# A change to a kernel

A Trainium2 kernel in raw Bass. Each change is traced through the code before it is run; then its result is given, and at the end why.

## The inputs

From the reference program:

~~~python
D_MODEL = 1024
BATCH = 1
SEQ = 512
DEPTH = 1
PLE_DIM = 256
HEAD_DIM = 64
D_CONF = 3 * D_MODEL // 8
D_SHORT = 3 * D_MODEL // 8
D_POOL = D_MODEL - D_CONF - D_SHORT
D_IN = 2 * D_CONF + 3 * D_SHORT + D_POOL
IN_SPLITS = tuple(int(v) for v in np.cumsum([D_CONF, D_CONF, D_SHORT, D_SHORT, D_SHORT]))
CONF_KERNEL = 31
SHORT_KERNEL = 3
POOL_WINDOWS = (2, 4, 8, 16)
N_POOL_GROUPS = len(POOL_WINDOWS)
POOL_GROUP = D_POOL // N_POOL_GROUPS
N_EXPERTS = 32
TOP_K = 4
D_EXPERT = D_MODEL
SWIGLU_LIMIT = 7.0
SWIGLU_ALPHA = 1.702
MOE_BLOCK = 128
LN_EPS = 1e-5
DEEPNORM_ALPHA = float((2 * DEPTH) ** 0.25)
DEEPNORM_BETA = float((8 * DEPTH) ** -0.25)
CTX_LEN = 256
GRID_W = 64
CHUNK = 64
EPS = 1e-6
A_HEADS = 8
A_DK = 128
A_DV = 128
A_CONV = 3
B_HEADS = 8
B_DK = 128
B_DV = 128
P_HEADS = 8
P_NKEYS = 128
P_EXPERTS = P_NKEYS * P_NKEYS
P_TOPK = 16
P_DQ = 128
P_BLOCK = 128
A_QKV = A_HEADS * (2 * A_DK + A_DV)
A_GATE = A_HEADS * A_DV
A_AB = 4 * A_HEADS
def setup_inputs(seed=0):
    out = dict(first_inputs(seed))
    for name, value in second_inputs(seed + 1).items():
        if name != "x":
            out[name + "_2"] = value
    return out
def setup_inputs(seed=0):
    import zlib
    import numpy as np
    out = dict(_drawn_inputs(seed))
    spreads = {}
    factors = {'conv_a_b': 3.426,
     'ln_a_b': 4.742,
     'router_b': 3.22,
     'b_gate_up': 8.0,
     'b_down': 6.585,
     'ln2_b': 2.712,
     'ctx_2': 6.857,
     'c_ctx_2': 8.0,
     'b_ada_2': 4.49,
     'norm1_w_2': 8.0,
     'a_log_2': 3.041,
     'gdn_norm_w_2': 8.0,
     'lb_logits_2': 8.0,
     'hg_norm_w_2': 8.0,
     'norm2_w_2': 8.0,
     'w_query_2': 8.0,
     'sub_keys_2': 8.0,
     'expert_u_2': 8.0,
     'expert_v_2': 8.0,
     'final_norm_w_2': 2.96}
    for name, (base, spread) in spreads.items():
        noise = np.random.default_rng([zlib.crc32(name.encode()), seed]).standard_normal(out[name].shape)
        drawn = base * np.exp(spread * noise) if base else spread * noise
        out[name] = __import__('jax').numpy.asarray(drawn.astype(out[name].dtype))
    for name, factor in factors.items():
        out[name] = (out[name] * factor).astype(out[name].dtype)
    return out
~~~

## The kernel

This version passes the check below. Parts that the changes do not touch are left out, as marked.

~~~python
from contextlib import ExitStack
import concourse.bass as bass
import numpy as np
from concourse import mybir
F32 = mybir.dt.float32
F32R = mybir.dt.float32r
U32 = mybir.dt.uint32
I32 = mybir.dt.int32
ACT = mybir.ActivationFunctionType
ALU = mybir.AluOpType
AX = mybir.AxisListType
P = 128
# ... lines 13 to 20 left out
class Order:
    def __init__(self, eng, sem):
        self.eng, self.sem = eng, sem
# ... lines 24 to 30 left out
    def link(self, ins):
        self.eng.wait_ge(self.sem, self.mark(ins))
def rounds(eng, n, body, *orders):
# ... lines 34 to 39 left out
    if n > 1:
        with eng.Fori(1, n) as i:
# ... lines 42 to 50 left out
def need(eng, sem, value):
    if not isinstance(value, int) or value > 0:
        eng.wait_ge(sem, value)
def high_part(eng, high, x):
    return eng.tensor_copy(high, x)
# ... lines 56 to 74 left out
    def sem(self, name):
        self.sems.append(self.nc.alloc_semaphore(f"{self.phase}_{name}"))
        return self.sems[-1]
    def block(self):
        return self.ctx.enter_context(self.nc.Block())
class Projection:
# ... lines 81 to 94 left out
    def loads(self, eng, after=None):
        def body(i):
            for n in range(self.SLOTS):
                need(eng, self.products, (i - 1) * self.SLOTS + n + 1)
                eng.dma_start(self.slots[:, n], self.w[i * self.SLOTS + (self.first + n)]).then_inc(self.loaded[n], 16)
                if after and not isinstance(i, int):
                    after(i - 1, n)
        rounds(eng, self.tiles // self.SLOTS, body)
# ... lines 103 to 121 left out
    def cut(self, eng):
        def body(i):
            for n in range(self.SLOTS):
                eng.wait_ge(self.loaded[n], 16 * (i + 1))
                high_part(eng, self.high[:, n], self.slots[:, n]).then_inc(self.high_made, 1)
                eng.wait_ge(self.high_made, i * self.SLOTS + n + 1)
                eng.tensor_tensor(self.low[:, n], self.slots[:, n], self.high[:, n].bitcast(F32), ALU.subtract).then_inc(self.low_made, 1)
        rounds(eng, self.tiles // self.SLOTS, body)
    def take(self, eng, copy):
        def body(i):
            for n in range(self.SLOTS):
                eng.wait_ge(self.products, i * self.SLOTS + n + 1)
                copy(i, n, self.psum[n % 2]).then_inc(self.taken, 1)
        rounds(eng, self.tiles // self.SLOTS, body)
class Marks:
    def __init__(self, sem, names):
        self.sem, self.names, self.done, self.waited = sem, names, 0, {}
# ... lines 139 to 143 left out
    def after(self, eng, name, h):
        value = h * len(self.names) + self.names.index(name) + 1
        if h >= 0 and value > self.waited.get(eng.engine, 0):
            self.waited[eng.engine] = value
            eng.wait_ge(self.sem, value)
class Steps:
    def __init__(self, sem, names):
        self.sem, self.names, self.at = sem, names, 0
# ... lines 152 to 156 left out
    def after(self, eng, name, i):
# ... lines 158 to 163 left out
        eng.wait_ge(self.sem, i * len(self.names) + count)
# ... lines 165 to 487 left out
TOP = 4
# ... lines 489 to 491 left out
def route_phase(nc, d):
    with Scope(nc, "route") as s:
# ... lines 494 to 503 left out
        before = s.sb("before", [P, P])
# ... lines 505 to 515 left out
        gates = s.sb("gates", [P, TT, TOP])
# ... lines 517 to 543 left out
        def _(v):
# ... lines 545 to 602 left out
            for t in range(TT):
                o.mark(v.tensor_scalar(gates[:, t], egate[:, t], esum[:, t:t + 1], None, ALU.mult))
            v.wait_ge(dve, o.now())
            at["gates"] = o.now()
# ... lines 607 to 617 left out
        def _(sp):
# ... lines 619 to 624 left out
            sp.wait_ge(dve, at["gates"])
            sp.dma_start(d["dest"], desti[:]).then_inc(stored, 16)
            sp.dma_start(d["gates"], gates[:]).then_inc(stored, 16)
# ... lines 628 to 707 left out
def expert_phase(nc, d):
    UNIT = 2 * D
    with Scope(nc, "moe") as s:
# ... lines 711 to 743 left out
        def spill(eng, body):
            eng.wait_ge(table_loaded, 16)
            used = eng.value_load(table[0:1, SPILL:SPILL + 1], min_val=0, max_val=SPILL - 1)
            with eng.Fori(EXPERTS, EXPERTS + SPILL) as i:
                with eng.If(i < used + EXPERTS):
                    body(i)
        def blocks(eng, first, body):
            for i in range(first, 2):
                body(i)
            with eng.Fori(2, EXPERTS) as i:
# ... lines 754 to 978 left out
        def _(v):
# ... lines 980 to 985 left out
            def low_gu(i, j):
                v.wait_ge(gu_high, 8 * i + (j + 1))
                slot = gu_slot[j]
                v.tensor_tensor(low[:, slot], raw[:, slot], high[:, slot].bitcast(F32), ALU.subtract).then_inc(gu_low, 1)
            def low_down(i, j):
                v.wait_ge(dn_high, 4 * i + (j + 1))
                slot = dn_slot[j]
                v.tensor_tensor(low[:, slot], raw[:, slot], high[:, slot].bitcast(F32), ALU.subtract).then_inc(dn_low, 1)
# ... lines 994 to 1070 left out
def combine_phase(nc, d):
    with Scope(nc, "combine") as s:
        acc = s.sb("acc", [P, TT, D])
        got = s.sb("got", [P, TT, TOP, D])
        gates = s.sb("gates", [P, TT, TOP])
# ... lines 1076 to 1102 left out
        def _(v):
# ... lines 1104 to 1109 left out
            for t in range(TT):
                v.wait_ge(gathered[t], 16 * TOP)
                for k in range(TOP):
                    o.link(v.scalar_tensor_tensor(acc[:, t], got[:, t, k], gates[:, t, k:k + 1], acc[:, t], ALU.mult, ALU.add))
# ... lines 1114 to 1134 left out
        def _(sp):
            sp.dma_start(dest[:], d["dest"]).then_inc(dest_loaded, 16)
            sp.dma_start(acc[:], d["rest"].rearrange("(t p) c -> p t c", p=P)).then_inc(rest_loaded, 16)
            sp.dma_start(gates[:], d["gates"]).then_inc(small, 16)
# ... lines 1139 to 1193 left out
HEADS = 8
# ... lines 1195 to 1294 left out
def delta_phase(nc, d):
# ... lines 1296 to 1300 left out
    with Scope(nc, "gdn") as s:
# ... lines 1302 to 1446 left out
        def _(act):
# ... lines 1448 to 1519 left out
            def gates(h):
# ... lines 1521 to 1532 left out
            for p in PERIODS:
                n, lev, ahead = p + 1, head(p), head(p + 1)
                for l in LV:
# ... lines 1536 to 1567 left out
                    if l == 2 and head(p - 1):
                        gates(p - 1)
# ... lines 1570 to 1973 left out
DENSE = 3 * P
# ... lines 1975 to 1979 left out
def scan_phase(nc, d):
# ... lines 1981 to 1987 left out
    with Scope(nc, "gla") as s:
# ... lines 1989 to 2083 left out
        def _(pool):
# ... lines 2085 to 2107 left out
            for n in range(PEER_KEYS // 4):
                pool.dma_start(d["gate_matrix"][4 * n:4 * n + 4].rearrange("m e t -> e m t"), zeros[:]).then_inc(gates_cleared, 16)
            pool.wait_ge(gates_cleared, 16 * PEER_KEYS // 4)
        @block.scalar
        def _(act):
# ... lines 2113 to 2169 left out
            def gates(h):
# ... lines 2171 to 2180 left out
            for p in PERIODS:
# ... lines 2182 to 2195 left out
                if head(p - 1):
                    gates(p - 1)
# ... lines 2198 to 2303 left out
        def _(ve):
# ... lines 2305 to 2369 left out
            def gated(h):
# ... lines 2371 to 2375 left out
            for p in PERIODS:
# ... lines 2377 to 2380 left out
                if head(p - 2):
                    gated(p - 2)
# ... lines 2383 to 2519 left out
                    if k % DC == 0:
                        pe.wait_ge(ready, c + 1)
                    one = slice(c * P, (c + 1) * P)
                    last = split_matmul(pe, bank[k % 4][:], (high[:, k % SLOTS, one], low_part[:, k % SLOTS, one]),
                                        (xh[:, c], xl[:, c]), start=c == 0, stop=c == DC - 1)
                last.then_inc(products, 1)
                if k == 2 * DC:
                    pe.wait_ge(made, 4)
                if k > 2 * DC:
                    sum_of(k - 2 * DC - 1)
            sum_of(DC - 1)
            for c in range(DC):
                pe.wait_ge(t_made, c + 1)
                last = pe.transpose(turn[c // 4][:, c % 4 * P:(c % 4 + 1) * P], t[:, c, SEQ - P:SEQ], ident[:])
                if c % 4 == 3:
                    last.then_inc(turned, 1)
        @block.scalar
        def _(act):
            def cut(k):
                act.wait_ge(w_l[k % SLOTS], 16 * (k // SLOTS + 1))
                need(act, products, k - SLOTS + 1)
                act.activation(high[:, k % SLOTS], raw[:, k % SLOTS], ACT.Copy).then_inc(w_high, 1)
            def sigmoid(n):
                act.activation(mg[:, n], mg[:, n], ACT.Sigmoid).then_inc(sigs, 1)
            cut(0)
            for c in range(DC):
                act.wait_ge(oa_l[c // 2], 16)
                act.activation(mh[:, c], oa[:, c], ACT.Copy).then_inc(oa_high, 1)
            for k in range(1, 4):
                cut(k)
            act.wait_ge(mg_l[0], 16)
            for n in range(DC):
                sigmoid(n)
            act.wait_ge(ob_l, 16)
            for n in range(DC):
                if n == 2:
                    act.wait_ge(mg_l[1], 16)
                if n > 1:
                    sigmoid(DC + n - 2)
                cut(n + 4)
                act.activation(th[:, n], ob[:, n], ACT.Copy).then_inc(ob_high, 1)
            sigmoid(2 * DC - 2)
            sigmoid(2 * DC - 1)
            for n in range(DC):
                cut(DC + n + 4)
                if n == 0:
                    act.wait_ge(products, DC)
                act.wait_ge(merged, n + 1)
                act.activation(mh[:, n], mg[:, n], ACT.Copy).then_inc(merged_high, 1)
            for n in range(DC):
                if 2 * DC + n + 4 < TILES:
                    cut(2 * DC + n + 4)
                act.wait_ge(taken, 2 * DC + n + 1)
                need(act, summed, n - 1)
                act.activation(sq[:, n % 2], x3[:, n], ACT.Square).then_inc(squared, 1)
            act.wait_ge(made, 4)
            act.wait_ge(summed, DC)
            act.activation(root[:], total[:], ACT.Ln, scale=1.0 / D, bias=eps[:]).then_inc(rooted, 1)
            act.wait_ge(rooted, 1)
            act.activation(root[:], root[:], ACT.Exp, scale=-0.5).then_inc(rooted, 1)
            for c in range(DC):
                act.wait_ge(scaled, c + 1)
                act.activation(t[:, c], t[:, c], ACT.Identity, bias=mod[:, SH2 + c, 0:1]).then_inc(t_made, 1)
                act.wait_ge(t_made, c + 1)
                act.activation(th[:, c], t[:, c], ACT.Copy).then_inc(t_high, 1)
            for n in range(2):
                act.wait_ge(turned, n + 1)
                act.activation(tok[:, n * 512:(n + 1) * 512], turn[n][:], ACT.Copy).then_inc(tok_made, 1)
            act.wait_ge(tok_made, 2)
KEYS, TOPK = 128, 16
LOW = -3e38
PEER_KEYS = 128
def peer_phase(nc, d, th, tl, tok):
    U1, PER = 12, 14
    LATER, VBASE, LAST = PER * HEADS, 2 * HEADS + PEER_KEYS, 2 * HEADS + 2 * PEER_KEYS
# ... lines 2595 to 2600 stand in the diff
        hh, hl = (s.sb(n, [P, 4, DENSE], F32R) for n in ("hidden_high", "hidden_low"))
        gel = s.sb("gelu", [P, STORES, DENSE])
        early = s.sb("early", [P, 10 * DENSE])
        shared = s.sb("shared", [P, 2 * DC * SEQ])
        top = s.sb("top", [P, TT, 2, TOPK])
        topi = s.sb("topi", [P, TT, 2, TOPK], U32)
        topf = s.sb("topf", [P, TT, 2, TOPK])
        best = s.sb("best", [P, TT, TOPK])
        besti = s.sb("besti", [P, TT, TOPK], U32)
        pos = s.sb("pos", [P, 2, TT, TOPK], U32)
        posf = s.sb("posf", [P, 2, TT, TOPK])
        negmax, esum = s.sb("negmax", [P, TT]), s.sb("esum", [P, TT])
        eg = s.sb("eg", [P, TT, TOPK])
        ramp = s.sb("ramp", [P, TOPK])
        tick, eps = s.sb("tick", [P, 1]), s.sb("eps", [P, 1])
        ident, ones = s.sb("ident", [P, P]), s.sb("ones", [P, P])
        token = s.sb("token", [P, TT])
        key1, key2, again = (s.sb(n, [P, TT, TOPK]) for n in ("key1", "key2", "again"))
        pair, gate = (s.sb(n, [P, TT, HEADS * TOPK]) for n in ("pair", "gate"))
        whole_gate = s.sb("whole_gate", [P, TD, HEADS * TOPK])
        cell = s.sb("cell", [P, TD, HEADS * TOPK], U32)
        mod, wf = s.sb("mod", [P, 6 * DC, 2]), s.sb("wf", [P, DC])
        expert = s.sb("expert", [P, HEADS * TOPK], U32)
        y = s.sb("y", [P, D])
        dots, acts = s.sb("dots", [P, HEADS * TOPK]), s.sb("acts", [P, HEADS * TOPK])
        ring = s.sb("ring", [P, RING, D])
        gated_tiles = early[:, 0:10 * DENSE].rearrange("p (a t) -> p a t", t=DENSE)
        hid, gates, prod = gated_tiles[:, 0:4], gated_tiles[:, 4:8], gated_tiles[:, 8:10]
        whole = shared[:].rearrange("p (a t) -> p a t", t=SEQ)
        keys = whole[:, 0:4].rearrange("p a t -> p (a t)").rearrange("p (h k) -> p h k", k=KEYS)
        qs = whole[:, 4:6]
        rest = whole[:, 6:8].rearrange("p a t -> p (a t)").rearrange("p (t c k) -> p t c k", t=TT, c=2)
        cand, cand2 = (whole[:, 8 + 2 * n:10 + 2 * n].rearrange("p a t -> p (a t)").rearrange("p (t k) -> p t k", t=TT) for n in range(2))
        is_at = whole[:, 12:16].rearrange("p a t -> p (a t)").rearrange("p (c k a) -> p c k a", c=2, a=TOPK)
        x3, out = whole[:, 0:DC], whole[:, DC:2 * DC]
        root = early[:, 0:SEQ]
        sq = [early[:, SEQ * (n + 1):SEQ * (n + 2)] for n in range(2)]
        bank = [s.ps(f"bank{n}", [P, SEQ]) for n in range(8)]
        score = [bank[4 + c][:].rearrange("p (t k) -> p t k", t=TT) for c in range(2)]
        unit_l = [s.sem(f"unit_loaded{n}") for n in range(4)]
        hid_stored = [s.sem(f"hidden_stored{n}") for n in range(STORES)]
        hid_l = [s.sem(f"hidden_loaded{n}") for n in range(4)]
        gates_l = [s.sem(f"gates_loaded{n}") for n in range(4)]
        names = ("keys_loaded", "made", "unit_high", "unit_low", "products", "taken",
                 "gated", "hidden_high", "hidden_low", "x3_loaded", "small_loaded", "dve_last", "squared", "summed", "rooted", "out_stored")
        (k_l, made, cut_high, cut_low, products, taken,
         gated, hid_high, hid_low, x_l, small, dve, squared, summed, rooted, stored) = (s.sem(n) for n in names)
        scattered = [s.sem(f"scattered{t}") for t in range(TD)]
        gathered = [s.sem(f"rows_gathered{n}") for n in range(RING)]
        used, acted, weighed, y_turned = (s.sem(n) for n in ("rows_used", "acted", "weighed", "y_turned"))
        R = [(t, c) for t in range(TT) for c in range(2)]
        n2 = lambda name: [f"{name}{t}{c}" for t, c in R]
        n1 = lambda name: [f"{name}{t}" for t in range(TT)]
        V = Marks(s.sem("dve_steps"), ["t0"] + n2("m") + ["t1"] + n2("i") + n2("r") + ["t2"] + n2("n") + ["t3"] + n2("j") + n1("cand") + ["t4"] + n1("bm")
                  + ["t5"] + n1("bi") + n1("br") + ["t6"] + n1("bn") + ["t7"] + n1("bj")
                  + ["negmax", "pos0", "pos1", "posf", "topf"] + [f"{n}{c}" for c in range(2) for n in ("is", "at", "e")]
                  + ["pair", "inv", "cell", "expert", "gates"])
        D2 = Marks(s.sem("dve_doubles"), [f"{n}{t}" for t in range(TD) for n in ("same", "their", "sum")] + ["whole"])
        A = Marks(s.sem("act_steps"), n1("exp"))
        T = Marks(s.sem("pe_steps"), ["scores"])
        block = s.block()
        at = {}
        flat = lambda a: a.rearrange("p c e -> p (c e)")
        is_query = lambda k: k < LATER and k % PER < 2
        u_tile = lambda k: k // PER * U1 + k % PER - 2 if k < LATER else U1 * HEADS + k - LATER
        head = lambda h: slice(h * TOPK, (h + 1) * TOPK)
        place_v = lambda j: EARLY + j + min((j + 1) // 2, HEADS * TOPK - EARLY)
        place_u = lambda j: j if j < EARLY else place_v(2 * (j - EARLY)) + 1
        beside_u = lambda k: min(max(2 * (k - VBASE + BESIDE_U // 2), 0), BESIDE_U)
        beside_v = lambda m: BESIDE_U + m * (2 * HEADS * TOPK - BESIDE_U) // PEER_KEYS
        dotted = lambda h: place_u((h + 1) * TOPK - 1)
        @block.vector
        def _(v):
            def low(k):
                slot = k % 4
                v.wait_ge(cut_high, k + 1)
                v.tensor_tensor(low_part[:, slot], raw[:, slot], high[:, slot].bitcast(F32), ALU.subtract).then_inc(cut_low, 1)
            v.wait_ge(made, 7)
            low_at = {"next": 0}
            def next_low():
                low(low_at["next"])
                low_at["next"] += 1
            for k in range(5):
                next_low()
            def step(name, h, last):
                V.after(v, last, h)
                V.mark(name, h, v.tensor_tensor(tick[:], tick[:], tick[:], ALU.add))
            for h in range(HEADS):
                T.after(v, "scores", h)
                lo, hi = slice(0, 8), slice(8, 16)
                A.after(v, f"exp{TT - 1}", h - 1)
                V.after(v, "gates", h - 1)
                V.mark("t0", h, v.tensor_tensor(tick[:], tick[:], tick[:], ALU.add))
                for t, c in R:
                    V.mark(f"m{t}{c}", h, v.max(top[:, t, c, lo], score[c][:, t]))
                next_low()
                step("t1", h, f"m{TT - 1}1")
                for t, c in R:
                    V.mark(f"i{t}{c}", h, v.max_index(topi[:, t, c, lo], top[:, t, c, lo], score[c][:, t]))
                next_low()
                for t, c in R:
                    V.mark(f"r{t}{c}", h, v.match_replace(rest[:, t, c], top[:, t, c, lo], score[c][:, t], LOW))
                next_low()
                step("t2", h, f"r{TT - 1}1")
                for t, c in R:
                    V.mark(f"n{t}{c}", h, v.max(top[:, t, c, hi], rest[:, t, c]))
                next_low()
                step("t3", h, f"n{TT - 1}1")
                for t, c in R:
                    V.mark(f"j{t}{c}", h, v.max_index(topi[:, t, c, hi], top[:, t, c, hi], rest[:, t, c]))
                next_low()
                for t in range(TT):
                    V.mark(f"cand{t}", h, v.tensor_tensor(cand[:, t].rearrange("p (a b) -> p a b", b=TOPK),
                                                          top[:, t, 0].unsqueeze(2).to_broadcast([P, TOPK, TOPK]),
                                                          top[:, t, 1].unsqueeze(1).to_broadcast([P, TOPK, TOPK]), ALU.add))
                next_low()
                step("t4", h, f"cand{TT - 1}")
                for t in range(TT):
                    V.mark(f"bm{t}", h, v.max(best[:, t, lo], cand[:, t]))
                step("t5", h, f"bm{TT - 1}")
                for t in range(TT):
                    V.mark(f"bi{t}", h, v.max_index(besti[:, t, lo], best[:, t, lo], cand[:, t]))
                next_low()
                for t in range(TT):
                    V.mark(f"br{t}", h, v.match_replace(cand2[:, t], best[:, t, lo], cand[:, t], LOW))
                next_low()
                step("t6", h, f"br{TT - 1}")
                for t in range(TT):
                    V.mark(f"bn{t}", h, v.max(best[:, t, hi], cand2[:, t]))
                step("t7", h, f"bn{TT - 1}")
                for t in range(TT):
                    V.mark(f"bj{t}", h, v.max_index(besti[:, t, hi], best[:, t, hi], cand2[:, t]))
                V.mark("negmax", h, v.tensor_scalar(negmax[:], best[:, :, 0], -1.0, None, ALU.mult))
                next_low()
                V.after(v, f"bj{TT - 1}", h)
                V.mark("pos0", h, v.tensor_scalar(pos[:, 0], besti[:], 4, None, ALU.logical_shift_right))
                V.mark("pos1", h, v.tensor_scalar(pos[:, 1], besti[:], TOPK - 1, None, ALU.bitwise_and))
                V.after(v, "pos1", h)
                V.mark("posf", h, v.tensor_copy(posf[:], pos[:]))
                V.mark("topf", h, v.tensor_copy(topf[:], topi[:]))
                for c, key in enumerate((key1, key2)):
                    V.after(v, "topf", h)
                    wide = [P, TT * TOPK, TOPK]
                    V.mark(f"is{c}", h, v.tensor_tensor(is_at[:, c], posf[:, c].rearrange("p t k -> p (t k)").unsqueeze(2).to_broadcast(wide),
                                                        ramp[:].unsqueeze(1).to_broadcast(wide), ALU.is_equal))
                    V.after(v, f"is{c}", h)
                    four = is_at[:, c].rearrange("p (t k) a -> p t k a", t=TT)
                    V.mark(f"at{c}", h, v.tensor_tensor(four, four, topf[:, :, c].unsqueeze(2).to_broadcast([P, TT, TOPK, TOPK]), ALU.mult))
# ... lines 2749 to 2752 left out
                V.mark("pair", h, v.scalar_tensor_tensor(pair[:, :, head(h)], key2[:], float(PEER_KEYS), key1[:], ALU.mult, ALU.add))
                A.after(v, f"exp{TT - 1}", h)
                V.mark("inv", h, v.reciprocal(esum[:], esum[:]))
                V.after(v, "inv", h)
                V.mark("cell", h, v.scalar_tensor_tensor(cell[:, :, head(h)], pair[:, 0:TD, head(h)], float(DENSE),
                                                         token[:, 0:TD].unsqueeze(2).to_broadcast([P, TD, TOPK]), ALU.mult, ALU.add))
                V.mark("expert", h, v.tensor_copy(expert[:, head(h)], pair[:, TD, head(h)]))
                V.mark("gates", h, v.tensor_tensor(gate[:, :, head(h)], eg[:], esum[:].unsqueeze(2).to_broadcast([P, TT, TOPK]), ALU.mult))
                next_low()
                if h:
                    V.after(v, "gates", h)
                    past = [P, TOPK, h * TOPK]
                    same = whole[:, 12:16].rearrange("p a t -> p (a t)")[:, 0:h * TOPK * TOPK].rearrange("p (k j) -> p k j", k=TOPK)
                    for t in range(TD):
                        D2.mark(f"same{t}", h - 1, v.tensor_tensor(same, pair[:, t, 0:h * TOPK].unsqueeze(1).to_broadcast(past),
                                                                   pair[:, t, head(h)].unsqueeze(2).to_broadcast(past), ALU.is_equal))
                        D2.after(v, f"same{t}", h - 1)
                        D2.mark(f"their{t}", h - 1, v.tensor_tensor(same, same, gate[:, t, 0:h * TOPK].unsqueeze(1).to_broadcast(past), ALU.mult))
                        D2.after(v, f"their{t}", h - 1)
                        D2.mark(f"sum{t}", h - 1, v.tensor_reduce(again[:, t], same, AX.X, ALU.add))
                        D2.after(v, f"sum{t}", h - 1)
                        if t < 2:
                            next_low()
                    D2.mark("whole", h - 1, v.tensor_tensor(whole_gate[:, :, head(h)], again[:, 0:TD], gate[:, 0:TD, head(h)], ALU.add))
                else:
                    next_low()
                    next_low()
                assert low_at["next"] == (h + 1) * PER + 5
            def gating(m):
                slot = m % 4
                v.wait_ge(gates_l[slot], 16 * (m // 4 + 1))
                v.wait_ge(hid_l[slot], 16 * (m // 4 + 1))
                need(v, hid_low, m - 1)
                v.tensor_tensor(prod[:, m % 2], hid[:, slot], gates[:, slot], ALU.mult).then_inc(gated, 1)
            def low_hidden(m):
                v.wait_ge(hid_high, m + 1)
                v.tensor_tensor(hl[:, m % 4], prod[:, m % 2], hh[:, m % 4].bitcast(F32), ALU.subtract).then_inc(hid_low, 1)
            def dot(j):
                n = place_u(j)
                v.wait_ge(gathered[n % RING], 16 * (n // RING + 1))
                v.scalar_tensor_tensor(ring[:, n % RING], ring[:, n % RING], 1.0, tok[:], ALU.mult, ALU.mult,
                                       accum_out=dots[:, j:j + 1]).then_inc(used, 1)
            def weigh(h):
                v.wait_ge(acted, h + 1)
                v.tensor_tensor(acts[:, head(h)], acts[:, head(h)], gate[:, TD, head(h)], ALU.mult).then_inc(weighed, 1)
            def row(j):
                n = place_v(j)
                v.wait_ge(weighed, j // TOPK + 1)
                v.wait_ge(gathered[n % RING], 16 * (n // RING + 1))
                v.wait_ge(used, n)
                if j:
                    v.scalar_tensor_tensor(y[:], ring[:, n % RING], acts[:, j:j + 1], y[:], ALU.mult, ALU.add).then_inc(used, 1)
                else:
                    v.tensor_scalar(y[:], ring[:, n % RING], acts[:, j:j + 1], None, ALU.mult).then_inc(used, 1)
            def turn(n):
                i, part = divmod(n - EARLY, 3)
                if n < EARLY:
                    dot(n)
                elif i >= HEADS * TOPK - EARLY:
                    row(n - HEADS * TOPK)
                elif part == 1:
                    dot(EARLY + i)
                else:
                    row(2 * i + part // 2)
            for k in range(LATER + 5, VBASE + 2):
                low(k)
                for n in range(beside_u(k - 1), beside_u(k)):
                    turn(n)
            gating(0)
            gating(1)
            low_hidden(0)
            gating(2)
            low_hidden(1)
            for m in range(PEER_KEYS):
                if VBASE + 2 + m < LAST:
# ... lines 2828 to 2834 stand in the diff
                        weigh(h)
                for n in range(beside_v(m), beside_v(m + 1)):
                    turn(n)
            o = Order(v, dve)
            v.wait_ge(x_l, 16)
            v.wait_ge(small, 32)
            v.wait_ge(products, LAST)
            v.wait_ge(y_turned, 1)
            for c in range(DC):
                o.mark(v.scalar_tensor_tensor(x3[:, c], bank[c][:], mod[:, G2 + c, 0:1], x3[:, c], ALU.mult, ALU.add))
            v.wait_ge(rooted, 2)
            for c in range(DC):
                o.mark(v.scalar_tensor_tensor(out[:, c], x3[:, c], wf[:, c:c + 1], root, ALU.mult, ALU.mult))
            at["out"] = o.now()
        @block.sync
        def _(sp):
            def source(k):
                if is_query(k):
                    return flat(d["w_query_2"][k // PER * 2 + k % PER])
                return flat(d["expert_u_2"][u_tile(k)]) if k < VBASE else d["expert_v_2"][k - VBASE]
            def load(k):
                need(sp, cut_low, k - 3)
                sp.dma_start(raw[:, k % 4], source(k)).then_inc(unit_l[k % 4], 16)
            def store_u(k):
                m = u_tile(k)
                sp.wait_ge(taken, k + 1)
                sp.dma_start(d["hidden"][m], gel[:, m % STORES]).then_inc(hid_stored[m % STORES], 16)
            def load_gated(m):
                need(sp, gated, m - 3)
                sp.dma_start(gates[:, m % 4], d["gate_matrix"][m]).then_inc(gates_l[m % 4], 16)
                sp.wait_ge(hid_stored[m % STORES], 16 * (m // STORES + 1))
                sp.dma_start(hid[:, m % 4], d["hidden"][m]).then_inc(hid_l[m % 4], 16)
            for k in range(LAST):
                load(k)
                if k == 1:
                    sp.dma_start(keys, d["keysT"]).then_inc(k_l, 16)
                if 4 <= k < VBASE + 4 and not is_query(k - 4):
                    store_u(k - 4)
                if k == VBASE + 2:
                    for t in range(TD):
                        sp.wait_ge(scattered[t], 16 * HEADS * TOPK)
                    for m in range(4):
                        load_gated(m)
                if k >= VBASE + 4:
                    load_gated(k - VBASE)
                if k == VBASE + 8:
                    V.after(sp, "gates", HEADS - 1)
                    sp.dma_start(x3, d["x3T"]).then_inc(x_l, 16)
                    sp.dma_start(mod[:], d["mod"]).then_inc(small, 16)
                    sp.dma_start(wf[:], d["final_norm_w_2"]).then_inc(small, 16)
            for c in range(DC):
                sp.wait_ge(dve, at["out"] - DC + c + 1)
                sp.dma_start(d["outT"][c], out[:, c]).then_inc(stored, 16)
            sp.wait_ge(stored, 16 * DC)
        @block.gpsimd
        def _(pool):
            pool.memset(ident[:], 0.0).then_inc(made, 1)
            pool.iota(ramp[:], [[1, TOPK]], base=0, channel_multiplier=0, allow_small_or_imprecise_dtypes=True).then_inc(made, 1)
            pool.iota(token[:], [[P, TT]], base=0, channel_multiplier=1, allow_small_or_imprecise_dtypes=True).then_inc(made, 1)
            pool.memset(tick[:], 0.0).then_inc(made, 1)
            pool.memset(ones[:], 1.0).then_inc(made, 1)
            pool.memset(eps[:], RMS_EPS).then_inc(made, 1)
            pool.wait_ge(made, 6)
            pool.affine_select(out=ident[:], in_=ident[:], compare_op=ALU.not_equal, fill=1.0, base=0,
                               pattern=[[-1, P]], channel_multiplier=1).then_inc(made, 1)
            cells = d["gate_matrix"].rearrange("m e t -> (m e t)").unsqueeze(1)
            def scatter(h, k, t):
                source = whole_gate if h else gate
                at_cell = bass.IndirectOffsetOnAxis(ap=cell[:, t, h * TOPK + k:h * TOPK + k + 1], axis=0)
                pool.indirect_dma_start(out=cells, out_offset=at_cell, in_=source[:, t, h * TOPK + k:h * TOPK + k + 1],
                                        in_offset=None).then_inc(scattered[t], 16)
            def gather(rows, j, n):
                need(pool, used, n - RING + 1)
                pool.indirect_dma_start(out=ring[:, n % RING], out_offset=None, in_=rows,
                                        in_offset=bass.IndirectOffsetOnAxis(ap=expert[:, j:j + 1], axis=0)).then_inc(gathered[n % RING], 16)
            u_rows = d["expert_u_rows"]
            v_rows = d["expert_v_2"].rearrange("a b c -> (a b) c")
            for h in range(HEADS):
                V.after(pool, "gates", h)
                D2.after(pool, "whole", h - 1)
                for t in range(TD):
# ... lines 2916 to 2927 stand in the diff
                slot, n = k % 4, SEQ if is_query(k) else DENSE
                pe.wait_ge(cut_low, k + 1)
                need(pe, taken, k - 3)
                for c in range(DC):
                    part = slice(c * P, (c + 1) * P)
                    last = split_matmul(pe, bank[slot][:, 0:n], (high[:, slot, part], low_part[:, slot, part]),
                                        (th[:, c, 0:n], tl[:, c, 0:n]), start=c == 0, stop=c == DC - 1)
                last.then_inc(products, 1)
            pe.wait_ge(made, 7)
            for k in range(VBASE):
                if k < LATER and k % PER == 3:
                    h = k // PER
                    if h == 0:
                        pe.wait_ge(k_l, 16)
                    pe.wait_ge(taken, h * PER + 2)
                    V.after(pe, f"r{TT - 1}1", h - 1)
                    for t, c in ((t, c) for c in range(2) for t in range(TT)):
                        last = pe.matmul(score[c][:, t], qs[:, c, t * P:(t + 1) * P], keys[:, h * 2 + c], start=True, stop=True)
                    T.mark("scores", h, last)
                unit(k)
            V.after(pe, f"r{TT - 1}1", HEADS - 1)
            for m in range(PEER_KEYS):
                k = VBASE + m
                slot = k % 4
                pe.wait_ge(cut_low, k + 1)
                pe.wait_ge(hid_low, m + 1)
                for c in (4, 5, 6, 7, 0, 1, 2, 3):
                    if m == 0 and c == 0:
                        pe.wait_ge(taken, VBASE)
                    part = slice(c * P, (c + 1) * P)
                    last = split_matmul(pe, bank[c][:, 0:DENSE], (high[:, slot, part], low_part[:, slot, part]), (hh[:, m % 4], hl[:, m % 4]),
                                        start=m == 0, stop=m == PEER_KEYS - 1)
                last.then_inc(products, 1)
            pe.wait_ge(used, 2 * HEADS * TOPK)
            for c in range(DC):
                last = pe.transpose(bank[c][:, DENSE:SEQ], y[:, c * P:(c + 1) * P], ident[:])
            last.then_inc(y_turned, 1)
            for c in range(DC):
                pe.wait_ge(squared, c + 1)
                pe.matmul(bank[0][:], ones[:], sq[c % 2], start=c == 0, stop=c == DC - 1).then_inc(summed, 1)
        @block.scalar
        def _(act):
            def cut(k):
                act.wait_ge(unit_l[k % 4], 16 * (k // 4 + 1))
                need(act, products, k - 3)
                act.activation(high[:, k % 4], raw[:, k % 4], ACT.Copy).then_inc(cut_high, 1)
            def take(k):
                act.wait_ge(products, k + 1)
                if is_query(k):
                    T.after(act, "scores", k // PER - 1)
                    act.activation(qs[:, k % PER], bank[k % 4][:], ACT.Copy).then_inc(taken, 1)
                else:
                    m = u_tile(k)
                    need(act, hid_stored[m % STORES], 16 * (m // STORES))
                    act.activation(gel[:, m % STORES], bank[k % 4][:, 0:DENSE], ACT.Gelu).then_inc(taken, 1)
            for k in range(3):
                cut(k)
            def exps(h):
                V.after(act, "negmax", h)
                for t in range(TT):
                    A.mark(f"exp{t}", h, act.activation(eg[:, t], best[:, t], ACT.Exp, bias=negmax[:, t:t + 1], accum_out=esum[:, t:t + 1]))
            def gelu(h):
                act.wait_ge(used, place_u((h + 1) * TOPK - 1) + 1)
                act.activation(acts[:, head(h)], dots[:, head(h)], ACT.Gelu).then_inc(acted, 1)
            def high_hidden(m):
                act.wait_ge(gated, m + 1)
                if m >= 4:
                    act.wait_ge(products, VBASE - 3 + m)
                act.activation(hh[:, m % 4], prod[:, m % 2], ACT.Copy).then_inc(hid_high, 1)
            for k in range(VBASE):
                if k == VBASE - 1:
                    high_hidden(0)
                    high_hidden(1)
                cut(k + 3)
                take(k)
                if k % PER == PER - 4 and k < LATER:
                    exps(k // PER)
            for m in range(PEER_KEYS):
                for h in range(HEADS):
                    if beside_v(m - 2) <= max(dotted(h), beside_v(0)) < beside_v(m - 1):
                        gelu(h)
                if VBASE + 3 + m < LAST:
                    cut(VBASE + 3 + m)
                if m + 2 < PEER_KEYS:
                    high_hidden(m + 2)
            for c in range(DC):
                act.wait_ge(dve, c + 1)
                need(act, summed, c - 1)
                act.activation(sq[c % 2], x3[:, c], ACT.Square).then_inc(squared, 1)
            act.wait_ge(summed, DC)
            act.activation(root, bank[0][:], ACT.Ln, scale=1.0 / D, bias=eps[:]).then_inc(rooted, 1)
            act.wait_ge(rooted, 1)
            act.activation(root, root, ACT.Exp, scale=-0.5).then_inc(rooted, 1)
def last_phases(nc, d):
    with Scope(nc, "kept") as s:
        th, tl = (s.sb(n, [P, DC, SEQ], F32R) for n in ("t_high", "t_low"))
        tok = s.sb("tok", [P, D])
        merge_phase(nc, d, th, tl, tok)
        peer_phase(nc, d, th, tl, tok)
PHASES = (mixer_phase, route_phase, expert_phase, combine_phase, input_phase, delta_phase, scan_phase, last_phases)
SCRATCH = {
    "hT": ((D, SEQ), F32), "mod": ((P, 6 * DC, 2), F32), "rows": ((BLOCKS * P, D), F32),
    "dest": ((P, TT, TOP), U32), "gates": ((P, TT, TOP), F32), "spill_table": ((1, SPILL + 1), I32), "rest": ((SEQ, D), F32),
    "expert_rows": ((BLOCKS * P, D), F32), "x2T": ((P, DC, SEQ), F32), "h2T": ((P, DC, TOK), F32),
    "zT": ((ONLY + BOTH, P, TOK), F32), "ab": ((P, TOK // P, AB), F32), "grow": ((2 * HEADS, TOK), F32),
    "oaT": ((HEADS, P, SEQ), F32), "obT": ((HEADS, P, SEQ), F32), "x3T": ((P, DC, SEQ), F32),
    "hidden": ((PEER_KEYS, P, DENSE), F32), "gate_matrix": ((PEER_KEYS, PEER_KEYS, DENSE), F32),
}
def program(nc, d):
    for name, (shape, dt) in SCRATCH.items():
        d[name] = nc.dram_tensor(name, shape, dt, kind="Internal").ap()
    for phase in PHASES:
        phase(nc, d)
def tiles(w):
    k, n = w.shape
    return w.reshape(k // P, P, n // P, P).transpose(2, 1, 0, 3)
def cols(a):
    return a.reshape(-1, P).T
def taps(a):
    return a.reshape(a.shape[0], -1, P).transpose(2, 1, 0)
def by_rows(w):
    return w.reshape(-1, P, w.shape[1]).transpose(1, 0, 2)
def layout(i):
    r = {"xT": i["x"][0].T, "pT": i["p"][0, 0].T, "ctxT": i["ctx_2"][0].T}
    for name in ("w_in", "w_out", "w_pa_2", "w_pb_2", "w_o_2", "w_query_2"):
        r[name] = tiles(i[name][0])
    r["w_ada_2"] = i["w_ada_2"][0].reshape(DC, P, ADA_ALL, ADA_COLS).transpose(2, 1, 0, 3)
    for name in ("conv_a_b", "ln_a_g", "ln_a_b", "pool_scale", "ln1_g", "ln1_b", "c_2", "b_ada_2", "norm1_w_2",
                 "gdn_norm_w_2", "hg_norm_w_2", "norm2_w_2"):
        r[name] = cols(i[name][0])
    for name in ("c_ctx_2", "final_norm_w_2"):
        r[name] = cols(i[name])
    for name in ("conv_a_w", "conv_b_w"):
        r[name] = taps(i[name][0])
    for name in ("router_w", "ple_w_gate", "ple_w_proj"):
        r[name] = by_rows(i[name][0])
    r["pool_w"], r["router_b"] = i["pool_w"][0], i["router_b"]
    r["ln2"] = np.stack([cols(i["ln2_g"][0]), cols(i["ln2_b"][0])], 1)
    r["w_gate_up"] = i["w_gate_up"][0].reshape(EXPERTS, 4, 2, P, 2, 2, 512).transpose(0, 5, 1, 3, 2, 4, 6).reshape(EXPERTS, 8, P, 2 * D)
    r["w_down"] = i["w_down"][0].reshape(EXPERTS, 4, 2, P, D).transpose(0, 1, 3, 2, 4).reshape(EXPERTS, 4, P, 2 * D)
    r["b_gate_up"], r["b_down"] = i["b_gate_up"][0], i["b_down"][0]
    w = i["w_in_2"][0]
    q, k, v, ga = (w[:, n * D:(n + 1) * D] for n in range(4))
    qb, ff, fb, ib, gb, ma, mb = (w[:, 4 * D + AB + n * D:4 * D + AB + (n + 1) * D] for n in range(7))
# ... lines 3072 to 3077 left out
    r["keysT"] = i["sub_keys_2"][0].reshape(2 * HEADS, PEER_KEYS, P).transpose(2, 0, 1)
    r["expert_u_2"] = i["expert_u_2"][0].reshape(PEER_KEYS, PEER_KEYS, DC, P).transpose(1, 3, 2, 0)
    r["expert_u_rows"] = i["expert_u_2"][0].reshape(PEER_KEYS, PEER_KEYS, D).transpose(1, 0, 2).reshape(PEER_KEYS * PEER_KEYS, D)
    r["expert_v_2"] = i["expert_v_2"][0].reshape(PEER_KEYS, PEER_KEYS, D).transpose(1, 0, 2)
# ... lines 3082 to 3092 left out
~~~

## The check

Each version is built for the chip and then run in the instruction-level simulator with its race detector on. The run must end, and the outputs must be finite and agree with the reference within bounds. A version can fail by a data race, a semaphore race, a deadlock, NaN or inf, wrong values, a read of memory that it has not written, or a refusal by the build. The simulator fills memory that was never written with NaN and refuses most reads of bytes that still belong to an earlier tile. The race detector takes semaphore waits and drains, with what follows from them, as order. Queue order serves between TensorE's matmuls and transposes, except in the row-tile case below; on another engine it does not order a compute instruction's write after an earlier compute instruction's read, whatever the distance. It also counts as data races, when nothing orders them, two engines on one PSUM bank and 32-partition quadrant, reads included; two matmuls from different row tiles of one tiling mode into one bank and quadrant; and two Pool instructions in which different Q7 cores both read or both write the same 16 partitions, the cores being counted from each operand's start partition. A wait on an engine's compute instruction covers its earlier compute instructions. Most reads of SBUF or PSUM bytes last written under another tensor's name are refused, padding included.

## Change 1, to the kernel above

~~~diff
--- before.py
+++ after.py
@@ -2595,6 +2595,7 @@
     TD = DENSE // P
     RING, EARLY, BESIDE_U = 6, 5 * TOPK, 0
     STORES = 4
+    FIRST_GATED = 4
     with Scope(nc, "peer") as s:
         raw = s.sb("raw", [P, 4, D])
         high, low_part = (s.sb(n, [P, 4, D], F32R) for n in ("high", "low"))
@@ -2828,7 +2829,7 @@
                     low(VBASE + 2 + m)
                 if m + 2 < PEER_KEYS:
                     low_hidden(m + 2)
-                if m + 3 < PEER_KEYS:
+                if m + 3 < FIRST_GATED:
                     gating(m + 3)
                 for h in range(HEADS):
                     if beside_v(m - 4) <= max(dotted(h), beside_v(0)) < beside_v(m - 3):
@@ -2916,12 +2917,21 @@
                     need(pool, scattered[t], 16 * TOPK * h)
                     for k in range(TOPK):
                         scatter(h, k, t)
-            for j in range(EARLY):
-                gather(u_rows, j, place_u(j))
-            for j in range(HEADS * TOPK):
-                gather(v_rows, j, place_v(j))
-                if j % 2 == 0 and EARLY + j // 2 < HEADS * TOPK:
-                    gather(u_rows, EARLY + j // 2, place_u(EARLY + j // 2))
+            at_place = {place_u(j): (u_rows, j) for j in range(HEADS * TOPK)}
+            at_place.update({place_v(j): (v_rows, j) for j in range(HEADS * TOPK)})
+            def gating(m):
+                slot = m % 4
+                pool.wait_ge(gates_l[slot], 16 * (m // 4 + 1))
+                pool.wait_ge(hid_l[slot], 16 * (m // 4 + 1))
+                pool.wait_ge(hid_low, m - 1)
+                pool.tensor_tensor(prod[:, m % 2], hid[:, slot], gates[:, slot], ALU.mult).then_inc(gated, 1)
+            for n in range(RING):
+                gather(*at_place[n], n)
+            for m in range(PEER_KEYS):
+                if m + FIRST_GATED < PEER_KEYS:
+                    gating(m + FIRST_GATED)
+                for n in range(beside_v(m) + RING, min(beside_v(m + 1) + RING, 2 * HEADS * TOPK)):
+                    gather(*at_place[n], n)
         @block.tensor
         def _(pe):
             def unit(k):
~~~

### Trace

1. The hunks, in order.
 - Hunk 1 adds `FIRST_GATED = 4`, a Python constant with no memory.
 - Hunk 2 narrows the Vector test to `m + 3 < FIRST_GATED`. It touches `prod`, `hid`, `gates` (all in `early`) and `gated`.
 - Hunk 3 replaces the Pool gather loops with a table `at_place`, a Pool `gating(m)` that also increments `gated`, six opening gathers, and a loop that mixes gatings with gathers. It touches `ring`, `gathered`, `used`, `gates_l`, `hid_l`, `hid_low` and `prod`.

2. Who gates what? With PEER_KEYS 128, Vector runs `gating(0)`, `gating(1)`, `gating(2)` before its loop. In the loop only m=0 satisfies 0+3 < 4, so it adds `gating(3)`. Pool runs `gating(m + 4)` for m=0..123, that is 4..127. Each index appears once, and the total on `gated` is 128, as the last `act.wait_ge(gated, m + 1)` needs with m=127.

3. Does the table keep the gather order? Here `place_v(j)` = 80 + j + min((j+1)//2, 48). The values for j=0,1,2,3 are 80, 82, 83, 85; `place_u(80)` = 81 and `place_u(81)` = 84. At the end `place_v(95)` = 223, `place_u(127)` = 222 and `place_v(127)` = 255. The places 0..255 are each used once.
 The loop issues 0..5, then for m=0 (`beside_v(m)` = 2m) 6 and 7, for m=60 126 and 127, and for m=124 254 and 255; m=125 gives an empty range. The ring order is the old one, and `need(pool, used, n - RING + 1)` still guards each slot.

4. Is the Pool operand legal? `prod`, `hid` and `gates` are fp32 views of the SBUF tensor `early`, and `tensor_tensor` is a GpSimd operation with no PSUM operand here. The bytes of `hid` and `gates` are awaited through `hid_l` and `gates_l`: slot 0 at m=4 asks for 32, the second load. No unwritten bytes are read.

5. Can the new order deadlock? Take a middle trip, Vector m=60.
 - `low_hidden(62)` needs `hid_high` 63, so ACT's `high_hidden(62)`, so `gated` 63, so Pool `gating(62)` on its trip 58.
 - That gating waits for `hid_low` 61, from `low_hidden(60)` on Vector trip 58. Earlier Pool gathers reach n=121 and need `used` 116, from turn 115 on Vector trip 57.
 - Turns 120 and 121 need gathers of Pool trip 57, behind `gating(61)`, which needs `hid_low` 60 from Vector trip 57.

 Every dependency points to an earlier trip. The SP side, `need(sp, gated, m - 3)` for `load_gated(62)`, needs 59 gatings, also earlier. At the last trip, `gating(127)` needs `hid_low` 126, from Vector trip 123. There is no cycle. `gelu(h)` and `weigh(h)` keep their two trips of distance.

6. Does Pool overwrite `prod` too soon? `pool.wait_ge(hid_low, m - 1)` at m=4 asks for 3, so `low_hidden(2)` has finished reading `prod[:, 0]`. `low_hidden(2)` itself waited on `hid_high` 3, so ACT's read of that half is finished as well. The slot reuse by itself is closed by that wait.

7. `gated` now has two incrementing engines. Is Vector's last increment ordered before Pool's first? On Vector the relevant stretch is `low_hidden(0)`, `gating(2)`, `low_hidden(1)`, then at m=0: `low(146)`, `low_hidden(2)`, `gating(3)`. So `low_hidden(2)` comes before `gating(3)` in the queue.
 Pool's `gating(4)` waits for `hid_low` 3, which is the increment of `low_hidden(2)`. That wait covers Vector instructions up to `low_hidden(2)`, and leaves out `gating(3)`.

8. Do the other two waits of `gating(4)` close it? They ask `gates_l[0]` and `hid_l[0]` for 32, from `load_gated(4)`, issued at k=148. Its own gate is `need(sp, gated, 1)`, met by `gating(0)`. Before it, SP passed `need(sp, cut_low, k - 3)` with 145, that is `low(144)`, also ahead of `gating(3)`. The opening gathers have n - 5 ≤ 0 and wait on nothing. The DMA of `load_gated(3)` is issued earlier on SP, but the Trainium skill says DMA completion is not FIFO per issuing engine, and even its completion would not show that `gating(3)` has run.
 Nothing printed orders `gating(3)` against Pool's `gating(4)`.

9. What hangs on that? Once `low_hidden(2)` is done, `gated` is 3, and either increment can make it 4. ACT's `high_hidden(3)` waits `act.wait_ge(gated, 4)` and then reads `prod[:, 1]`, which `gating(3)` writes. If `gating(4)` supplied the fourth count, ACT reads `prod[:, 1]` without an order.
 The same value 4 is asked for by `load_gated(7)`. One wait value is reachable by two different increments.

10. Is this limited to the handover? For `gated` 1, 2 and 3 Pool cannot contribute: it needs `hid_low` 3, which follows `gating(2)`. `gated` 5 needs both contested increments, hence is sound. `gating(5)` needs `hid_low` 4, which follows `high_hidden(3)`; from there on Pool alone increments. Only the fourth count is ambiguous.

11. Does timing hide it? Vector starts `gating(3)` directly behind `low_hidden(2)` if its slot is loaded, while Pool needs the semaphore first and, by the Trainium skill, is about twice as slow on two inputs. The numbers would probably come out right in a run. A detector that takes semaphore waits as order still sees two unordered engines meeting one wait.

12. At the tail, ACT writes `sq` and `root` over `early`. It waits on `dve`, which follows `products` at LAST, hence `hid_low` 128 and Pool's `gating(127)`. That reuse is closed.

13. Weighing: deadlock, bounds and operand rules close. The fault is the handover on `gated`, where Vector's `gating(3)` and Pool's `gating(4)` are unordered and the wait for 4 accepts either. The unordered access to `prod[:, 1]` follows from it, so the semaphore race ranks ahead of the data race. Wrong values are unlikely given the timing. The forecast is a semaphore race on `gated`.

Verdict before the run: it fails with a semaphore race (chance of passing: 8 in 100).

### Result

The version failed with a semaphore race.

~~~text
SemaphoreRace: Pool (I-19602) increments semaphore 122:peer_gated from 4 to 5 and is not ordered after Activation (I-29184)'s wait for it >= 4, which can be met by DVE (I-15744) (incremented it to 4) and also by this update: on hardware the wait may pass after either.
~~~

## Trying a fix

Steps 8 to 10 found it: Vector's `gating(3)` takes `peer_gated` to 4, ACT waits for 4, and Pool's `gating(4)`, the named 4-to-5 update, is ordered after neither. Pool must await count 4; one wait before its loop covers every later gating.

~~~diff
--- before.py
+++ after.py
@@ -2928,4 +2928,5 @@
             for n in range(RING):
                 gather(*at_place[n], n)
+            pool.wait_ge(gated, FIRST_GATED)
             for m in range(PEER_KEYS):
                 if m + FIRST_GATED < PEER_KEYS:
~~~

Only Vector can now supply counts 1 to 4, and Pool's first increment follows them, so waits for 4 on ACT and SP have one meaning. The new wait risks deadlock, but `gating(3)` needs only its loads and `hid_low` 2, and Vector reaches it before any `turn`; the six gathers are already issued. A second fault in the Pool gatings, hidden so far, remains possible; the slot and `prod` waits appear to cover theirs. Chance of passing: 88 in 100.

The patched version passed the check.

The pass confirms the handover in the simulator; the patched version was not run on a chip. The patch cures the fault. It gives up any overlap of `gating(4)` with `gating(3)`, which use different halves of `prod`. The forecast's "needs only its loads and `hid_low` 2" leaves out Vector's queue: `low(146)` and `low_hidden(2)` come first, but neither needs a Pool gating.

## Why change 1 failed

An increment that a `>=` wait does not count, but by which it can also be met, must be ordered after that wait, or after the increments that it counts. Before the change all gatings sat on Vector, so the counts rose in its order. A chip could be harmed: if Pool counted first, ACT could copy `prod[:, 1]` before `gating(3)` wrote it.

The trace in hindsight. The forecast was right. Step 7 decided it with "and leaves out `gating(3)`", step 8 tested the remaining waits, and step 9 named the value and the reader.

Step 10 holds as well: `gating(5)` needs `hid_low` 4 from `low_hidden(3)`, which follows `gating(3)` in Vector's queue.

The failing run had Vector first, as step 11 expected, and it named the semaphore race that step 13 ranked first. The unordered read of `prod[:, 1]` was not reported; in the patched version ACT's wait for 4 can be met by Vector alone. The pass of that version also bears out the deadlock closure in step 5, in the simulator.

To carry over. When part of a loop moves to another engine but keeps incrementing the same semaphore, check at the handover that the new engine's first increment is ordered behind the old engine's last one, or behind every wait that the old one should meet.
